# A change to a kernel

A Trainium2 kernel in raw Bass. Each change is traced through the code before it is run; then its result is given, and at the end why.

## The inputs

From the reference program:

~~~python
D_MODEL = 1024
BATCH = 1
SEQ = 512
DEPTH = 1
CHUNK = 64
Q_BLOCK = 128
EPS = 1e-6
GLA_HEADS = 4
GLA_DK = D_MODEL // 2 // GLA_HEADS
GLA_DV = D_MODEL // GLA_HEADS
GLA_GATE_RANK = 16
GLA_GATE_TEMP = 16.0
DSA_HEADS = 8
DSA_HEAD_DIM = 128
IDX_HEADS = 8
IDX_DIM = 64
TOPK_MAX = 256
N_GROUPS = 4
EXPERTS_PER_GROUP = 8
N_EXPERTS = N_GROUPS * EXPERTS_PER_GROUP
TOP_K_EXPERTS = 2
EXPERT_HIDDEN = D_MODEL // 2
GLA_QK_W = GLA_HEADS * GLA_DK
GLA_V_W = GLA_HEADS * GLA_DV
DSA_W = DSA_HEADS * DSA_HEAD_DIM
IN_SPLITS = (GLA_QK_W, GLA_QK_W, GLA_V_W, GLA_GATE_RANK, GLA_V_W,
             DSA_W, DSA_W, DSA_W, IDX_HEADS * IDX_DIM, IDX_DIM, IDX_HEADS,
             D_MODEL, D_MODEL)
IN_WIDTH = sum(IN_SPLITS)
kernel_name = "hybrid_gla_dsa_hiermoe_block"
_drawn_inputs = setup_inputs
def setup_inputs(seed: int = 0) -> dict:
    key = jax.random.key(seed)
    ks = jax.random.split(key, 24)
    f32 = jnp.float32
    L, D, F = DEPTH, D_MODEL, EXPERT_HIDDEN
    def nrm(k, shape, scale):
        return jax.random.normal(k, shape, f32) * scale
    return {
        "x": nrm(ks[0], (BATCH, SEQ, D), 1.0),
        "norm1_g": 1.0 + nrm(ks[1], (L, D), 0.05),
        "w_in": nrm(ks[2], (L, D, IN_WIDTH), D ** -0.5),
        "gla_w_a2": nrm(ks[3], (L, GLA_GATE_RANK, GLA_QK_W), GLA_GATE_RANK ** -0.5),
        "gla_b_a": nrm(ks[4], (L, GLA_QK_W), 0.02),
        "gla_norm_g": 1.0 + nrm(ks[5], (L, GLA_DV), 0.05),
        "dsa_q_norm_g": 1.0 + nrm(ks[6], (L, DSA_HEAD_DIM), 0.05),
        "dsa_k_norm_g": 1.0 + nrm(ks[7], (L, DSA_HEAD_DIM), 0.05),
        "idx_k_ln_g": 1.0 + nrm(ks[8], (L, IDX_DIM), 0.05),
        "idx_k_ln_b": nrm(ks[9], (L, IDX_DIM), 0.02),
        "w_branch_gla": nrm(ks[10], (L, GLA_V_W, D), GLA_V_W ** -0.5),
        "w_branch_dsa": nrm(ks[11], (L, DSA_W, D), DSA_W ** -0.5),
        "w_out": nrm(ks[12], (L, D, D), D ** -0.5),
        "norm2_g": 1.0 + nrm(ks[13], (L, D), 0.05),
        "w_router_group": nrm(ks[14], (L, D, N_GROUPS), D ** -0.5),
        "b_router_group": nrm(ks[15], (L, N_GROUPS), 0.01),
        "w_router_expert": nrm(ks[16], (L, D, N_EXPERTS), D ** -0.5),
        "b_router_expert": nrm(ks[17], (L, N_EXPERTS), 0.01),
        "w_exp_gate": nrm(ks[18], (L, N_EXPERTS, D, F), D ** -0.5),
        "w_exp_up": nrm(ks[19], (L, N_EXPERTS, D, F), D ** -0.5),
        "w_exp_down": nrm(ks[20], (L, N_EXPERTS, F, D), F ** -0.5),
    }
def setup_inputs(seed=0):
    import zlib
    import numpy as np
    out = dict(_drawn_inputs(seed))
    spreads = {}
    factors = {'gla_b_a': 5.175,
     'dsa_q_norm_g': 3.841,
     'dsa_k_norm_g': 3.947,
     'idx_k_ln_b': 3.817,
     'b_router_group': 31.508,
     'b_router_expert': 5.509}
    for name, (base, spread) in spreads.items():
        noise = np.random.default_rng([zlib.crc32(name.encode()), seed]).standard_normal(out[name].shape)
        drawn = base * np.exp(spread * noise) if base else spread * noise
        out[name] = __import__('jax').numpy.asarray(drawn.astype(out[name].dtype))
    for name, factor in factors.items():
        out[name] = (out[name] * factor).astype(out[name].dtype)
    return out
~~~

## The kernel

This version passes the check below. Parts that the changes do not touch are left out, as marked.

~~~python
from contextlib import ExitStack
import numpy as np
import concourse.bass as bass
from concourse import mybir
ALU = mybir.AluOpType
ACT = mybir.ActivationFunctionType
F32 = mybir.dt.float32
F32R = mybir.dt.float32r
BF16 = mybir.dt.bfloat16
I32 = mybir.dt.int32
U32 = mybir.dt.uint32
AX = mybir.AxisListType.X
P = 128
# ... lines 14 to 17 left out
TOP_E = 2
SLOTS = 64
NEG = -1.0e30
# ... lines 21 to 25 left out
    def did(self, instruction):
        instruction.then_inc(self.sem, 1)
        self.n += 1
        return self.n
    def settle(self, n=None):
        self.eng.wait_ge(self.sem, self.base + (self.n if n is None else n))
def encoder_block(nc, x, norm1_g, w_in, gla_w_a2, gla_b_a, gla_norm_g, dsa_q_norm_g, dsa_k_norm_g,
# ... lines 33 to 35 left out
    _, S, D = x.shape
    RANK = gla_w_a2.shape[1]
    DK = D // 2 // 4
    DV = gla_norm_g.shape[1]
    GH = D // DV
    HD = dsa_q_norm_g.shape[1]
    H = D // HD
    ID = idx_k_ln_g.shape[1]
    G = w_router_group.shape[2]
    NE = w_router_expert.shape[2]
# ... lines 46 to 49 left out
    T = S // P
    K = D // P
# ... lines 52 to 59 left out
    PAIRS = S * TOP_E
    MORE = (PAIRS - 1) // SLOTS
    ROWS = (NE + MORE) * SLOTS
    FIRST_MORE = NE * SLOTS
    MAX_TILES = S // SLOTS
# ... lines 65 to 72 left out
    row_token = nc.dram_tensor("row_token", (ROWS, 1), I32).ap()
# ... lines 74 to 76 left out
    with ExitStack() as ctx:
        def sem(name):
            return ctx.enter_context(nc.semaphore(name))
        def sb(name, shape, dt=F32):
            return ctx.enter_context(nc.sbuf_tensor(name, shape, dt))
# ... lines 82 to 86 left out
        bank = [ctx.enter_context(nc.psum_tensor(f"bank{i}", [P, 512], F32)) for i in range(8)]
        def piece(i, n=1, words=None, off=0):
            return arena[:, i * PIECE + off:i * PIECE + off + (words or n * PIECE - off)]
        def piece_r(i, words=PIECE, off=0):
# ... lines 91 to 99 left out
        dv = piece(6).rearrange("p (t d) -> p t d", t=T)
        gqT = piece(8, words=2048).rearrange("p (h t) -> p h t", h=GH)
        gk = piece(8, words=2048, off=2048).rearrange("p (t n) -> p t n", t=T)
        gates = [piece(i).rearrange("p (j t) -> p j t", j=K) for i in (5, 8)]
        wout_sb = [piece(i).rearrange("p (k n) -> p k n", k=K) for i in (4, 6)]
        mixT = piece(3).rearrange("p (k t) -> p k t", k=K)
        x_sb = piece(9).rearrange("p (t d) -> p t d", t=T)
        AT, BT = [piece(i).rearrange("p (k t) -> p k t", k=K) for i in (9, 10)]
        AT_lo, BT_lo = [piece_r(i).rearrange("p (k t) -> p k t", k=K) for i in (9, 10)]
        AT_hi, BT_hi = [piece_r(i).rearrange("p (k t) -> p k t", k=K) for i in (0, 7)]
        h2T = piece(9).rearrange("p (k t) -> p k t", k=K)
        xn = piece(10).rearrange("p (t d) -> p t d", t=T)
        qiT = piece(10).rearrange("p (h t) -> p h t", h=IH)
        x2 = piece(10).rearrange("p (t d) -> p t d", t=T)
        def m2(off, words):
            return work[:, off:off + words]
        SMALL = ID + 32 + IH
        wsm = m2(0, K * SMALL).rearrange("p (k n) -> p k n", k=K)
        wsm_lo = piece_r(11, K * SMALL).rearrange("p (k n) -> p k n", k=K)
        wsm_hi = piece_r(11, K * SMALL, K * SMALL).rearrange("p (k n) -> p k n", k=K)
        ki_raw, ki_cen, ki_sq = m2(832, 512), m2(1344, 512), m2(1856, 512)
        kiT = m2(2368, 512)
        relu = [m2(2880, 512), m2(832, 512)]
        wiT = m2(2880, 512)
        g_abs, g_min, g_log, g_kd = [piece(9, words=512, off=512 * i) for i in range(4)]
        wa2 = piece(9, words=GH * DK, off=2048)
        sq = [m2(0, 512), m2(512, 512)]
        rms = [m2(1024, 512), m2(1536, 512)]
        state = [piece(10, words=1024, off=1024 * i).rearrange("p (h v) -> p h v", h=GH) for i in range(2)]
        oscr = [m2(2816 + DV * i, DV) for i in range(GH)]
        gnorm = m2(3840, DV)
        prob = [m2(512 * i, 512) for i in range(3)]
        probT = [m2(1536 + 512 * i, 512) for i in range(3)]
        zrow = m2(3072, D)
        mtmp = [m2(512 * i, 512) for i in range(2)]
# ... lines 135 to 145 stand in the diff
            both = arena[:, a * PIECE:(b + 1) * PIECE]
            wgu.append((piece(a).rearrange("p (k f) -> p k f", k=K), piece(b).rearrange("p (k f) -> p k f", k=K),
                        both.rearrange("p (q w) -> p q w", w=PIECE)[:, ::(b - a), :].rearrange(
                            "p q (k f) -> p q k f", k=K)))
            wdn.append(piece(c).rearrange("p (k d) -> p k d", k=F // P))
        xg = [arena[:, 9 * PIECE + 1024 * i:9 * PIECE + 1024 * (i + 1)] for i in range(3)]
        hTe = [m2(512 * i, 512).rearrange("p (k s) -> p k s", k=K) for i in range(3)]
        silu_g, hid = m2(1536, 256), m2(1792, 256)
        hidT = m2(2048, 256).rearrange("p (c h s) -> p c h s", c=2, h=2)
        y_sb = [m2(2304 + 512 * i, 512) for i in range(3)]
        yg = [arena[:, 1024 * i:1024 * (i + 1)] for i in range(TOP_E * T)]
        ident = sb("ident", [P, P])
# ... lines 158 to 161 left out
        before = sb("before", [P, P], BF16)
        ones_b = sb("ones_b", [P, P], BF16)
# ... lines 164 to 167 left out
        bias = [bias0] + [sb(f"bias{i}", [P, (i + 1) * P]) for i in range(1, T)]
# ... lines 169 to 184 left out
        brt = sb("brt", [G + NE, 1])
        wr = sb("wr", [P, K, G + NE])
        tokid = sb("tokid", [P, T], I32)
        eio = sb("eio", [P, NE])
        gio = sb("gio", [P, NE])
        tio = sb("tio", [P, MORE])
        lg = sb("lg", [P, T, 8])
        tg = sb("tg", [P, T, G])
        v8 = sb("v8", [P, T, 8])
        i8 = sb("i8", [P, T, 8], U32)
        gid = sb("gid", [P, T])
        gw = sb("gw", [P, T])
        eid = sb("eid", [P, TOP_E, T])
        wt = sb("wt", [P, TOP_E, T])
        mask_b = sb("mask_b", [P, T, NE], BF16)
        rk = sb("rk", [P, TOP_E, T])
        rtmp = sb("rtmp", [P, TOP_E, T])
        isov = sb("isov", [P, TOP_E, T])
        rowf = sb("rowf", [P, TOP_E, T])
# ... lines 204 to 226 stand in the diff
        w_loaded = [sem(f"w_loaded{i}") for i in range(4)]
        wgu_loaded = [sem(f"wgu_loaded{i}") for i in range(3)]
        wdn_loaded = [sem(f"wdn_loaded{i}") for i in range(3)]
        xg_loaded = [sem(f"xg_loaded{i}") for i in range(3)]
        y_stored = [sem(f"y_stored{i}") for i in range(3)]
        yg_loaded = [sem(f"yg_loaded{i}") for i in range(TOP_E * T)]
        h2s_stored = [sem(f"h2s_stored{i}") for i in range(2)]
        B_IQ, B_GQ, B_GK, B_GV, B_GR, B_Q, B_DV, B_SA, B_END = 0, 1, 2, 3, 5, 7, 11, 13, 17
# ... lines 235 to 251 left out
        def _(sp):
            def load_quarter(q, src):
                sp.dma_start(quarter(w_raw, q), src).then_inc(w_loaded[q % 4], 16)
# ... lines 255 to 258 left out
            sp.wait_ge(s["wsm_zeroed"], 1)
            with nc.allow_non_contiguous_dma(reason="a few narrow columns, once"):
# ... lines 261 to 268 left out
                sp.dma_start(brt[0:G, :], b_router_group.rearrange("a p -> p a")).then_inc(small, 16)
# ... lines 270 to 330 left out
        def _(pe):
            mm, tr = nc.tensor.matmul, nc.tensor.transpose
# ... lines 333 to 504 left out
            def attend(u):
# ... lines 506 to 512 left out
                last.then_inc(s["av_done"], 1)
            pe.wait_ge(s["qk_ready"], 2 * H)
            pe.wait_ge(s["AT_ready"], 2 * T)
# ... lines 516 to 530 left out
            with pe.Fori(0, K, 2) as f:
                for j in range(2):
                    pe.wait_ge(s["f_free"], f + (j + 1))
                    for i, (src_hi, src_lo, which) in enumerate(((AT_hi, AT_lo, "AT"), (BT_hi, BT_lo, "BT"))):
                        q = Q_P + 2 * j + i
                        pe.wait_ge(s[which + "_hi_ready"], K)
                        pe.wait_ge(s["whi_ready"], f * 2 + (q + 1))
                        hi, lo = quarter(w_hi, q), quarter(w_lo, q)
                        for w, h in ((hi, src_hi), (hi, src_lo), (lo, src_hi)):
                            if h is src_lo:
                                pe.wait_ge(s[which + "_lo_ready"], K)
                            if w is lo:
                                pe.wait_ge(s["wlo_ready"], f * 2 + (q + 1))
                            for k in range(K):
                                last = mm(bank[2 * j + i][:, :], w[:, k, :], h[:, k, :],
                                          start=(w is hi and h is src_hi and k == 0), stop=(w is lo and k == K - 1))
                    last.then_inc(s["f_ready"], 1)
            def h2_transposes(t):
                pe.wait_ge(s["h2_ready"], t + 1)
                for hf in range(2):
                    if t >= 1:
                        pe.wait_ge(s["h2T_ready"], 2 * (t - 1) + hf + 1)
                    for k in range(4):
# ... lines 554 to 561 stand in the diff
                        pe.wait_ge(s["x2_ready"], 2 * (t - 2) + hf + 1)
                    for k in range(K):
                        last = mm(bank[4 + 2 * (t % 2) + hf][:, :], mixT[:, k, t * P:(t + 1) * P],
                                  wout_sb[hf][:, k, :], start=(k == 0), stop=(k == K - 1))
# ... lines 566 to 590 stand in the diff
                              ident[0:SLOTS, 0:SLOTS])
                last.then_inc(done, 1)
            def gate_up(sl, done):
                for k in range(K):
                    for hf in range(2):
                        last = mm(bank[0][hf * SLOTS:(hf + 1) * SLOTS, :], hTe[sl][:, k, :],
                                  wgu[sl][2][:, :, k, hf * HALF:(hf + 1) * HALF], start=(k == 0), stop=(k == K - 1))
                last.then_inc(done, 1)
            def hidden_transposes(done):
                for c in range(2):
                    last = tr(bank[5][:, c * P:(c + 1) * P], hid[:, c * P:(c + 1) * P], ident[:, :])
                last.then_inc(done, 1)
            def down(sl, done):
# ... lines 604 to 607 left out
                last.then_inc(done, 1)
            def run_expert(e, sl, up_round, has_next=True):
# ... lines 610 to 613 left out
                pe.wait_ge(s["he_ready"], e + 1)
# ... lines 615 to 617 left out
                pe.wait_ge(s["hid_ready"], e + 1)
                hidden_transposes(s["hidT_ps"])
                pe.wait_ge(s["hidT_ready"], e + 1)
# ... lines 621 to 645 left out
        def _(act):
            A = nc.scalar.activation
            act.wait_ge(s["eps_ready"], 1)
            for t in range(T):
                act.wait_ge(x_loaded[t], 16)
                A(xn[:, t, :], x_sb[:, t, :], ACT.Square, scale=float(D) ** -0.5,
                  accum_out=ms[:, t:t + 1]).then_inc(s["ms_ready"], 1)
# ... lines 653 to 657 left out
            done = [0]
# ... lines 659 to 733 left out
            for j in range(2 * H):
# ... lines 735 to 745 left out
                if r == 2:
                    act.wait_ge(s["o_ready"], 2 * t + 2)
                    for h in range(GH):
                        last = A(oscr[h], bank[3 + h // 2][:, (h % 2) * DV:(h % 2 + 1) * DV], ACT.Square,
                                 scale=float(DV) ** -0.5, accum_out=oms[:, t, h:h + 1])
# ... lines 751 to 762 left out
            def gate_tile(n):
                before_tile(N_SA + n)
                act.wait_ge(s["acc_ready"], N_SA + n + 1)
                A(gates[n // K][:, n % K, :], bank[n % 2][:, :], ACT.Exp, scale=-1.0)\
                    .then_inc(acc_free[n % 2], 1)
            def hi_of(dst, src, k, done_):
                A(dst[:, k, :], src[:, k, :], ACT.Copy).then_inc(s[done_], 1)
            first_free = max(u for u in range(UNITS) if gate_tiles(u)) + 1
            for u in range(UNITS + 2):
                if u < UNITS:
                    for n in gate_tiles(u):
                        gate_tile(n)
                    if u >= first_free:
                        act.wait_ge(s["acc_ready"], N_END)
# ... lines 777 to 780 left out
                    act.wait_ge(s["lmax_ready"], u + 1)
                    A(prob[u % 3][:, 0:n], prob[u % 3][:, 0:n], ACT.Exp, bias=nmx[:, u:u + 1],
                      scale=float(HD) ** -0.5, accum_out=psm[:, u:u + 1]).then_inc(s["prob_ready"], 1)
                if u >= 2:
                    v = u - 2
                    n = (v % T + 1) * P
                    act.wait_ge(s["pT_ready"], v + 1)
                    if v >= 3:
                        act.wait_ge(s["av_done"], v - 2)
                    A(probT[v % 3][:, 0:n], bank[4 + v % 2][:, 0:n], ACT.Copy).then_inc(s["pT_evicted"], 1)
                    if v % T == 0 and v >= T:
                        act.wait_ge(s["av_done"], v)
                        h = v // T - 1
                        A(BT[:, h, :], bank[6 + h % 2][:, :], ACT.Copy).then_inc(s["BT_ready"], 1)
                if u >= first_free and u - first_free < H - 2:
                    act.wait_ge(s["BT_ready"], u - first_free + 1)
                    hi_of(BT_hi, BT, u - first_free, "BT_hi_ready")
            act.wait_ge(s["av_done"], UNITS)
            A(BT[:, H - 1, :], bank[6 + (H - 1) % 2][:, :], ACT.Copy).then_inc(s["BT_ready"], 1)
            act.wait_ge(s["BT_ready"], H)
# ... lines 801 to 806 stand in the diff
                    act.wait_ge(h2s_stored[t % 2], 16 * (t // 2))
                    act.wait_ge(s["h2T_ps"], 2 * (t - 2) + 2)
                A(h2s[t % 2], x2[:, t, :], ACT.Square, scale=float(D) ** -0.5,
                  accum_out=ms[:, t:t + 1]).then_inc(s["h2_ms"], 1)
                act.wait_ge(s["h2_ms"], t + 1)
                A(ms[:, t:t + 1], ms[:, t:t + 1], ACT.Sqrt, bias=eps[:, 0:1]).then_inc(s["h2_rs"], 1)
                act.wait_ge(s["h2_ready"], t + 1)
                act.dma_start(h2_rows[t * P:(t + 1) * P, :], h2s[t % 2]).then_inc(h2s_stored[t % 2], 16)
                for hf in range(2):
# ... lines 816 to 824 stand in the diff
            A(wt[:, 1, :], wt[:, 1, :], ACT.Exp).then_inc(s["eexp_out"], 1)
            def store_y(row, sl, done):
                for hf in range(2):
                    act.dma_start(y_rows[bass.ds(row, SLOTS), hf * 512:(hf + 1) * 512],
                                  y_sb[sl][hf * SLOTS:(hf + 1) * SLOTS, :]).then_inc(done, 16)
            def run_expert(e, sl, rounds):
                act.wait_ge(s["gu_ready"], e + 1)
                A(silu_g, bank[0][:, 0:HALF], ACT.Silu).then_inc(s["silu_ready"], 1)
                act.wait_ge(s["hidT_ps"], e + 1)
                A(hidT, bank[5][:, 0:HALF].rearrange("p (c h s) -> p c h s", c=2, h=2), ACT.Copy)\
                    .then_inc(s["hidT_ready"], 1)
                act.wait_ge(s["y_ready"], e + 1)
                act.wait_ge(y_stored[sl], rounds * 32 + 32)
                A(y_sb[sl], bank[1][:, :], ACT.Copy).then_inc(s["act_s"], 1)
                act.wait_ge(s["act_s"], e + (T + 1))
# ... lines 840 to 846 left out
            with act.If(n_more > 0):
                with act.Fori(0, n_more) as t:
                    act.wait_ge(s["m_gu"], t + 1)
                    A(silu_g, bank[0][:, 0:HALF], ACT.Silu).then_inc(s["m_silu"], 1)
                    act.wait_ge(s["m_hT"], t + 1)
                    A(hidT, bank[5][:, 0:HALF].rearrange("p (c h s) -> p c h s", c=2, h=2), ACT.Copy)\
                        .then_inc(s["m_hTs"], 1)
                    act.wait_ge(s["m_y"], t + 2)
                    act.wait_ge(y_stored[2], 32 * (E3 // 3 + 1))
                    act.wait_ge(s["m_st"], t * 32 + 32)
                    A(y_sb[2], bank[1][:, :], ACT.Copy).then_inc(s["act_s"], 1)
                    act.wait_ge(s["act_s"], t + (NE + T + 1))
                    store_y(t * SLOTS + FIRST_MORE, 2, s["m_st"])
            for t in range(T):
                act.wait_ge(s["out_ready"], t + 1)
                act.dma_start(outd[:, t, :], x2[:, t, :]).then_inc(s["out_stored"], 16)
            act.wait_ge(s["out_stored"], 16 * T)
        @block.vector
        def _(dve):
            V = nc.vector
            st = Steps(dve, s["dve_s"])
# ... lines 868 to 874 left out
                V.tensor_scalar(xn[:, t, :], x_sb[:, t, :], rs[:, t:t + 1], None, ALU.mult).then_inc(s["xn_ready"], 1)
            dve.wait_ge(s["small_loaded"], 16 * SMALL_DMAS)
            dve.wait_ge(s["wsm_hi_ready"], 1)
            V.tensor_tensor(wsm_lo, wsm, wsm_hi.bitcast(F32), ALU.subtract).then_inc(s["wsm_lo_ready"], 1)
# ... lines 879 to 884 left out
            V.tensor_copy(ki_raw[0:ID, :], bank[6][0:ID, :]).then_inc(s["ki_evicted"], 1)
# ... lines 886 to 899 left out
            V.tensor_scalar(kiT[0:ID, :], kiT[0:ID, :], lngb[:, 1:2], None, ALU.add).then_inc(s["kiT_ready"], 1)
# ... lines 901 to 944 left out
                V.tensor_tensor(g_log, g_min, g_abs, ALU.subtract).then_inc(s["la_ready"], 1)
                topk_round()
                dve.wait_ge(s["kd_ready"], t + 1)
                V.tensor_tensor(gk[:, t, :], gk[:, t, :], g_kd, ALU.mult).then_inc(s["kdec_ready"], 1)
# ... lines 949 to 962 left out
                V.tensor_tensor(qk[:, j, :], qk[:, j, :], rms[j % 2], ALU.mult).then_inc(s["qk_ready"], 1)
# ... lines 964 to 1009 left out
            for u in range(UNITS + 1):
                if u < UNITS:
                    i = u % T
                    n = (i + 1) * P
                    dve.wait_ge(s["logit_ready"], u + 1)
                    if u >= 3:
                        dve.wait_ge(s["pT_ready"], u - 2)
# ... lines 1017 to 1020 left out
                    V.tensor_scalar(nmx[:, u:u + 1], mxl[:, u:u + 1], -float(HD) ** -0.5, None, ALU.mult)\
                        .then_inc(s["lmax_ready"], 1)
                if u >= 1:
                    v = u - 1
                    n = (v % T + 1) * P
                    dve.wait_ge(s["prob_ready"], v + 1)
                    st.did(V.reciprocal(prc[:, v:v + 1], psm[:, v:v + 1]))
                    st.settle()
                    V.tensor_scalar(prob[v % 3][:, 0:n], prob[v % 3][:, 0:n], prc[:, v:v + 1], None, ALU.mult)\
                        .then_inc(s["probn_ready"], 1)
# ... lines 1031 to 1035 left out
            for i in range(2):
                dve.wait_ge(acc_free[i], N_END // 2)
                dve.wait_ge(s["av_done"], UNITS)
                V.engine_nop().then_inc(s["f_free"], 1)
            sigmoid(0)
            for f in range(K):
                b0 = 2 * (f % 2)
                dve.wait_ge(s["f_ready"], f + 1)
                st.settle()
                st.did(V.tensor_tensor(mixT[:, f, :], bank[b0][:, :], gates[0][:, f, :], ALU.mult))
                V.tensor_tensor(mtmp[f % 2], bank[b0 + 1][:, :], gates[1][:, f, :], ALU.mult)\
                    .then_inc(s["f_free"], 1)
                st.settle()
                dve.wait_ge(s["f_free"], f + 3)
                V.tensor_tensor(mixT[:, f, :], mixT[:, f, :], mtmp[f % 2], ALU.add).then_inc(s["mix_ready"], 1)
                if f + 1 < K:
# ... lines 1052 to 1058 stand in the diff
                                    x2[:, t, hf * BLK:(hf + 1) * BLK], ALU.add).then_inc(s["x2_ready"], 1)
                dve.wait_ge(s["h2_rs"], t + 1)
                st.did(V.reciprocal(rs[:, t:t + 1], ms[:, t:t + 1]))
                st.settle()
# ... lines 1063 to 1108 stand in the diff
            st.did(V.tensor_scalar(wt[:, 0, :], wt[:, 1, :], 1.0, None, ALU.add))
            st.settle()
            st.did(V.tensor_tensor(gw[:, :], gw[:, :], wt[:, 0, :], ALU.mult))
            st.settle()
# ... lines 1113 to 1169 stand in the diff
                dve.wait_ge(s["silu_ready"], e + 1)
                V.tensor_tensor(hid, silu_g, bank[0][:, HALF:F], ALU.mult).then_inc(s["hid_ready"], 1)
                if has_next:
                    dve.wait_ge(s["xg_T"], e + 2)
                    evict_gathered((sl + 1) % 3, s["he_ready"])
            dve.wait_ge(s["xg_T"], 1)
            evict_gathered(0, s["he_ready"])
            with dve.Fori(0, E3 // 3) as r:
# ... lines 1178 to 1181 left out
            dve.wait_ge(s["own_ready"], 1)
            n_more = dve.value_load(own_i[0:1, MORE:MORE + 1], min_val=0, max_val=MORE)
            with dve.If(n_more > 0):
                with dve.Fori(0, n_more) as t:
                    dve.wait_ge(s["m_T"], t + 1)
# ... lines 1187 to 1189 left out
                    last.then_inc(s["m_he"], 1)
                    dve.wait_ge(s["m_silu"], t + 1)
                    V.tensor_tensor(hid, silu_g, bank[0][:, HALF:F], ALU.mult).then_inc(s["m_hid"], 1)
            for t in range(T):
                for k in range(TOP_E):
                    dve.wait_ge(yg_loaded[TOP_E * t + k], 16)
# ... lines 1196 to 1200 left out
                last.then_inc(s["out_ready"], 1)
        @block.gpsimd
        def _(pool):
            Q = nc.gpsimd
            st = Steps(pool, s["pool_s"])
# ... lines 1206 to 1208 left out
            Q.memset(eps[:, :], EPS).then_inc(s["eps_ready"], 1)
            step(Q.memset(gaT[:, :], 1.0))
            Q.memset(wsm[:, :, :], 0.0).then_inc(s["wsm_zeroed"], 1)
# ... lines 1212 to 1230 left out
            Q.memset(bias0[0:CHUNK, CHUNK:P], NEG).then_inc(s["bias_ready"], 1)
# ... lines 1232 to 1238 left out
            pool.engine_nop().then_inc(s["consts_done"], 1)
            def split_lo(first, end):
                for q in range(first, end):
                    pool.wait_ge(s["whi_ready"], q + 1)
                    Q.tensor_tensor(quarter(w_lo, q), quarter(w_raw, q), quarter(w_hi, q).bitcast(F32),
                                    ALU.subtract).then_inc(s["wlo_ready"], 1)
            tab = row_token.rearrange("(p n) a -> p (n a)", p=SLOTS)
            pool.dma_start(tab, no_token[0:SLOTS, :]).then_inc(s["table_zero"], 16)
            with nc.allow_non_contiguous_dma(reason="the routers' columns"):
                pool.dma_start(wr[:, :, G:G + NE], w_router_expert[0].rearrange("(k p) n -> p k n", p=P))\
                    .then_inc(s["wr_loaded"], 16)
            pool.wait_ge(s["xn_ready"], T)
            pool.dma_start(wa2[0:RANK, :], gla_w_a2[0]).then_inc(s["gla_loaded"], 16)
            pool.dma_start(wa2[RANK:RANK + 1, :], gla_b_a).then_inc(s["gla_loaded"], 16)
            pool.dma_start(gnorm[:, :], gla_norm_g[0].partition_broadcast(P)).then_inc(s["gla_loaded"], 16)
            split_lo(0, N_SA)
            pool.wait_ge(s["o_normed"], T)
            step(Q.memset(zrow, 0.0))
            zp = (ROWS - FIRST_MORE) // 8
            pool.dma_start(y_rows[FIRST_MORE:ROWS].rearrange("(p r) d -> p r d", r=8),
                           zrow[0:zp].unsqueeze(1).to_broadcast([zp, 8, D])).then_inc(s["rows_zeroed"], 16)
            split_lo(N_SA, Q_P + 4)
            for src, lo, hi, which in ((AT, AT_lo, AT_hi, "AT"), (BT, BT_lo, BT_hi, "BT")):
                for k in range(K):
                    pool.wait_ge(s[which + "_hi_ready"], k + 1)
                    Q.tensor_tensor(lo[:, k, :], src[:, k, :], hi[:, k, :].bitcast(F32), ALU.subtract)\
                        .then_inc(s[which + "_lo_ready"], 1)
            split_lo(Q_P + 4, Q_END)
            pool.wait_ge(s["mix_ready"], K)
# ... lines 1268 to 1280 stand in the diff
            pool.wait_ge(s["idx_loaded"], 16)
            for i in range(2):
                pool.wait_ge(h2s_stored[i], 16 * (T // 2))
            def gather(sl, tokens, done):
                pool.indirect_dma_start(
# ... lines 1286 to 1292 stand in the diff
                gather(e % 3, idx_all[:, e:e + 1], xg_loaded[e % 3])
            pool.wait_ge(s["own_ready"], 1)
# ... lines 1295 to 1300 stand in the diff
                        pool.wait_ge(s["m_T"], t)
                    pool.dma_start(idx_more[:, :], row_token[FIRST_MORE + t * SLOTS:FIRST_MORE + (t + 1) * SLOTS, :])\
                        .then_inc(s["m_idx"], 16)
                    pool.wait_ge(s["m_idx"], 16 * (t + 1))
                    gather(0, idx_more[:, :], s["m_xg"])
            with pool.If(n_more > 0):
# ... lines 1307 to 1312 stand in the diff
                        out=yg[TOP_E * t + k], out_offset=None, in_=y_rows,
                        in_offset=bass.IndirectOffsetOnAxis(ap=row_i[:, k, t:t + 1], axis=0),
                        bounds_check=ROWS - 1, oob_is_err=False).then_inc(yg_loaded[TOP_E * t + k], 16)
_NAMES = ['x', 'norm1_g', 'w_in', 'gla_w_a2', 'gla_b_a', 'gla_norm_g', 'dsa_q_norm_g', 'dsa_k_norm_g',
          'idx_k_ln_g', 'idx_k_ln_b', 'w_branch_gla', 'w_branch_dsa', 'w_out', 'norm2_g',
          'w_router_group', 'b_router_group', 'w_router_expert', 'b_router_expert',
          'w_exp_gate', 'w_exp_up', 'w_exp_down']
# ... lines 1320 to 1328 left out
    shape = arrays["x_in"].shape
# ... lines 1330 to 1333 left out
~~~

## The check

Each version is built for the chip and then run in the instruction-level simulator with its race detector on. The run must end, and the outputs must be finite and agree with the reference within bounds. A version can fail by a data race, a semaphore race, a deadlock, NaN or inf, wrong values, a read of memory that it has not written, or a refusal by the build. The simulator fills memory that was never written with NaN and refuses most reads of bytes that still belong to an earlier tile.

## Change 1, to the kernel above

~~~diff
--- before.py
+++ after.py
@@ -135,11 +135,12 @@
         h2s = [m2(1024 * i, 1024) for i in range(2)]
         g2b = m2(2048, 1024)
         lgT = m2(3072, 512)
-        le = m2(0, T * NE).rearrange("p (t e) -> p t e", t=T)
-        pen = m2(128, T * NE).rearrange("p (t e) -> p t e", t=T)
-        oh = m2(256, TOP_E * T * NE).rearrange("p (k t e) -> p k t e", k=TOP_E, t=T)
-        cnt, more, xinc, mbase = [m2(1024 + NE * i, NE) for i in range(4)]
-        own = m2(512, MORE * NE).rearrange("p (m e) -> p m e", m=MORE)
+        le = m2(3584, T * NE).rearrange("p (t e) -> p t e", t=T)
+        oh = m2(3584 + T * NE, TOP_E * T * NE).rearrange("p (k t e) -> p k t e", k=TOP_E, t=T)
+        pen = m2(3584 + 3 * T * NE, TOP_E * NE).rearrange("p (k e) -> p k e", k=TOP_E)
+        own = piece(9, words=MORE * NE, off=3072).rearrange("p (m e) -> p m e", m=MORE)
+        base_of = piece(9, words=T * NE, off=3072 + MORE * NE).rearrange("p (t e) -> p t e", t=T)
+        cnt, more, xinc, mbase = [piece(9, words=NE, off=3072 + (MORE + T + i) * NE) for i in range(4)]
         slot_pieces = [(0, 5, 8), (1, 7, 6), (2, 3, 4)]
         wgu, wdn = [], []
         for a, b, c in slot_pieces:
@@ -204,23 +205,23 @@
         tabf = sb("tabf", [P, TOP_E, T])
         row_i = sb("row_i", [P, TOP_E, T], I32)
         tab_i = sb("tab_i", [P, TOP_E, T], I32)
+        tab_more = sb("tab_more", [P, TOP_E, T], I32)
         ownf = sb("ownf", [P, MORE + 1])
         own_i = sb("own_i", [P, MORE + 1], I32)
         idx_all = sb("idx_all", [SLOTS, NE], I32)
         idx_more = sb("idx_more", [SLOTS, 1], I32)
-        names = """consts_done eps_ready small_loaded wsm_zeroed ms_ready xn_ready xT_ready hT_hi_ready hT_lo_ready wsm_hi_ready wsm_lo_ready whi_ready wlo_ready AT_hi_ready AT_lo_ready BT_hi_ready BT_lo_ready wout_loaded
-            acc_ready small_ready ki_evicted small_evicted ki_mean_ready ki_cen_ready ki_sq_ready ki_var_ready
-            kiT_ready wi_ps wi_ready qiT_ready idx_logit_ready relu_ready relu_used
-            qk_sq_ready qk_ms_ready qk_rms_ready qk_ready bias_ready
-            gv_ready a_ready a_abs a_exp la_ready suf_ready kd_ready kdec_ready ind_ready decay_ready kv_ready
-            state_ready o_ready oms_ready o_normed oT_ready AT_ready
-            logit_ready lmax_ready prob_ready probn_ready pT_ready pT_evicted av_done BT_ready
-            gates_ready f_free f_ready mix_ready x_again x_out_ready x2_ready h2_ms h2_ready h2_stored h2T_ps h2T_ready
-            lgT_ps lgT_ready lg_ps gexp_in gexp_out eexp_in eexp_out maskb_ready rank_ready tab_ready
-            table_zero scattered idx_loaded own_ready
-            wring_free xg_T he_ready gu_ready silu_ready hid_ready hidT_ps hidT_ready y_ready
-            m_w m_idx m_xg m_T m_he m_gu m_silu m_hid m_hT m_hTs m_y m_st
-            wr_loaded rows_zeroed oln_ready rs_ready ki_std_ready ors_ready h2_rs gla_loaded g2_loaded out_ready out_stored dve_s act_s pool_s""".split()
+        names = """consts_done eps_ready small_loaded wsm_zeroed ms_ready xn_ready xT_ready hT_hi_ready hT_lo_ready
+            wsm_hi_ready wsm_lo_ready whi_ready wlo_ready AT_hi_ready AT_lo_ready BT_hi_ready BT_lo_ready
+            wout_loaded acc_ready small_ready ki_evicted small_evicted ki_mean_ready ki_cen_ready ki_sq_ready
+            ki_var_ready kiT_ready wi_ps wi_ready idx_logit_ready relu_ready relu_used qk_sq_ready qk_ms_ready
+            qk_rms_ready qk_ready bias_ready a_ready a_abs a_exp la_ready suf_ready kd_ready kdec_ready
+            ind_ready decay_ready kv_ready state_ready o_ready oms_ready o_normed oT_ready AT_ready logit_ready
+            lmax_ready prob_ready probn_ready pT_ready pT_evicted av_done BT_ready f_free f_ready mix_ready
+            x_again x_out_ready x2_ready h2_ms h2_ready h2T_ps h2T_ready lgT_ps lgT_ready lg_ps gexp_in gexp_out
+            eexp_in eexp_out maskb_ready rank_ready counts_ready tab_ready rows_ready scattered_more table_zero
+            scattered idx_loaded own_ready xg_T he_ready gu_ready silu_ready hid_ready hidT_ps hidT_ready
+            y_ready m_w m_idx m_xg m_T m_he m_gu m_silu m_hid m_hT m_hTs m_y m_st wr_loaded rows_zeroed rs_ready
+            ki_std_ready ors_ready h2_rs gla_loaded g2_loaded out_ready out_stored dve_s act_s pool_s""".split()
         s = {n: sem(n) for n in names}
         acc_free = [sem(f"acc_free{i}") for i in range(2)]
         x_loaded = [sem(f"x_loaded{i}") for i in range(T)]
@@ -554,8 +555,26 @@
                         last = tr(bank[hf][:, k * P:(k + 1) * P], h2s[t % 2][:, (4 * hf + k) * P:(4 * hf + k + 1) * P],
                                   ident[:, :])
                     last.then_inc(s["h2T_ps"], 1)
+            def router_logits(t):
+                pe.wait_ge(s["h2T_ready"], 2 * t + 2)
+                for k in range(K):
+                    last = mm(bank[0][0:G + NE, 0:P], wr[:, k, :], h2T[:, k, t * P:(t + 1) * P],
+                              start=(k == 0), stop=(k == K - 1))
+                last.then_inc(s["lgT_ps"], 1)
+                pe.wait_ge(s["lgT_ready"], t + 1)
+                tr(bank[3][:, 0:G + NE], lgT[0:G + NE, t * P:(t + 1) * P],
+                   ident[0:G + NE, 0:G + NE]).then_inc(s["lg_ps"], 1)
+            def ranks(t):
+                pe.wait_ge(s["maskb_ready"], t + 1)
+                if t >= 1:
+                    pe.wait_ge(s["tab_ready"], t)
+                for j in range(t + 1):
+                    last = mm(bank[2][:, t * NE:(t + 1) * NE], (before if j == t else ones_b)[:, :],
+                              mask_b[:, j, :], start=(j == 0), stop=(j == t))
+                last.then_inc(s["rank_ready"], 1)
             pe.wait_ge(s["mix_ready"], K)
             pe.wait_ge(s["wout_loaded"], 32)
+            pe.wait_ge(s["wr_loaded"], 16)
             for t in range(T):
                 for hf in range(2):
                     if t >= 2:
@@ -566,25 +585,17 @@
                     last.then_inc(s["x_out_ready"], 1)
                 if t >= 1:
                     h2_transposes(t - 1)
+                    if t >= 2:
+                        ranks(t - 2)
+                    router_logits(t - 1)
             h2_transposes(T - 1)
-            pe.wait_ge(s["h2T_ready"], 2 * T)
-            pe.wait_ge(s["wr_loaded"], 16)
-            for k in range(K):
-                last = mm(bank[2][0:G + NE, :], wr[:, k, :], h2T[:, k, :], start=(k == 0), stop=(k == K - 1))
-            last.then_inc(s["lgT_ps"], 1)
-            pe.wait_ge(s["lgT_ready"], 1)
-            for t in range(T):
-                last = tr(bank[3][:, t * (G + NE):(t + 1) * (G + NE)], lgT[0:G + NE, t * P:(t + 1) * P],
-                          ident[0:G + NE, 0:G + NE])
-            last.then_inc(s["lg_ps"], 1)
-            pe.wait_ge(s["maskb_ready"], 1)
-            for t in range(T):
-                for j in range(t + 1):
-                    mm(bank[4][:, t * NE:(t + 1) * NE], (before if j == t else ones_b)[:, :], mask_b[:, j, :],
-                       start=(j == 0), stop=(j == t))
+            ranks(T - 2)
+            router_logits(T - 1)
+            ranks(T - 1)
             for j in range(T):
-                last = mm(bank[5][:, 0:NE], ones_b[:, :], mask_b[:, j, :], start=(j == 0), stop=(j == T - 1))
-            last.then_inc(s["rank_ready"], 1)
+                last = mm(bank[3][:, 0:NE], ones_b[:, :], mask_b[:, j, :],
+                          start=(j == 0), stop=(j == T - 1))
+            last.then_inc(s["counts_ready"], 1)
             def gather_transposes(b, done):
                 for k in range(K):
                     last = tr(bank[4][:, k * SLOTS:(k + 1) * SLOTS], xg[b][0:SLOTS, k * P:(k + 1) * P],
@@ -801,6 +812,7 @@
             for h in range(H - 2, H):
                 hi_of(BT_hi, BT, h, "BT_hi_ready")
             split_hi(Q_END - 1)
+            act.wait_ge(s["rows_zeroed"], 16)
             for t in range(T):
                 act.wait_ge(s["x2_ready"], 2 * t + 2)
                 if t >= 2:
@@ -816,9 +828,9 @@
                     act.wait_ge(s["h2T_ps"], 2 * t + hf + 1)
                     A(h2T[:, 4 * hf:4 * hf + 4, t * P:(t + 1) * P],
                       bank[hf][:, :].rearrange("p (k t) -> p k t", k=4), ACT.Copy).then_inc(s["h2T_ready"], 1)
-            act.wait_ge(s["lgT_ps"], 1)
-            act.wait_ge(s["rows_zeroed"], 16)
-            A(lgT[0:G + NE, :], bank[2][0:G + NE, :], ACT.Identity, bias=brt[:, 0:1]).then_inc(s["lgT_ready"], 1)
+                act.wait_ge(s["lgT_ps"], t + 1)
+                A(lgT[0:G + NE, t * P:(t + 1) * P], bank[0][0:G + NE, 0:P], ACT.Identity,
+                  bias=brt[:, 0:1]).then_inc(s["lgT_ready"], 1)
             act.wait_ge(s["gexp_in"], 1)
             A(tg[:, :, :], tg[:, :, :], ACT.Exp).then_inc(s["gexp_out"], 1)
             act.wait_ge(s["eexp_in"], 1)
@@ -1052,7 +1064,8 @@
                     sigmoid(f + 1)
             dve.wait_ge(s["x_again"], 16)
             dve.wait_ge(s["g2_loaded"], 16)
-            for t in range(T):
+            dve.wait_ge(s["rows_zeroed"], 16)
+            def add_and_norm(t):
                 for hf in range(2):
                     dve.wait_ge(s["x_out_ready"], 2 * t + hf + 1)
                     V.tensor_tensor(x2[:, t, hf * BLK:(hf + 1) * BLK], bank[4 + 2 * (t % 2) + hf][:, :],
@@ -1063,46 +1076,100 @@
                 dve.wait_ge(s["x2_ready"], 2 * t + 2)
                 V.scalar_tensor_tensor(h2s[t % 2], x2[:, t, :], rs[:, t:t + 1], g2b, ALU.mult, ALU.mult)\
                     .then_inc(s["h2_ready"], 1)
-            dve.wait_ge(s["lg_ps"], 1)
-            for i in range(2):
-                dve.wait_ge(h2s_stored[i], 16 * (T // 2))
-            lps = bank[3][:, 0:T * (G + NE)].rearrange("p (t n) -> p t n", t=T)
+            def choose(t):
+                logits_ = bank[3][:, 0:G + NE]
+                dve.wait_ge(s["lg_ps"], t + 1)
+                st.did(V.tensor_copy(lg[:, t, 0:G], logits_[:, 0:G]))
+                st.did(V.tensor_copy(le[:, t, :], logits_[:, G:G + NE]))
+                st.settle()
+                st.did(V.max(v8[:, t, :], lg[:, t, :]))
+                st.settle()
+                st.did(V.max_index(i8[:, t, :], v8[:, t, :], lg[:, t, :]))
+                st.did(V.tensor_scalar(tg[:, t, :], lg[:, t, 0:G], v8[:, t, 0:1], None, ALU.subtract))
+                st.settle()
+                st.did(V.tensor_copy(gid[:, t:t + 1], i8[:, t, 0:1]))
+                st.settle()
+                st.did(V.tensor_scalar(pen[:, 0, :], gio[:, :], gid[:, t:t + 1], NEG, ALU.not_equal, ALU.mult))
+                st.settle()
+                st.did(V.tensor_tensor(le[:, t, :], le[:, t, :], pen[:, 0, :], ALU.add))
+                st.settle()
+                st.did(V.max(v8[:, t, :], le[:, t, :]))
+                st.settle()
+                st.did(V.max_index(i8[:, t, :], v8[:, t, :], le[:, t, :]))
+                st.settle()
+                st.did(V.tensor_copy(eid[:, :, t], i8[:, t, 0:TOP_E]))
+                st.settle()
+                for k in range(TOP_E):
+                    st.did(V.tensor_scalar(oh[:, k, t, :], eio[:, :], eid[:, k, t:t + 1], None, ALU.is_equal))
+                st.settle()
+                V.tensor_tensor(mask_b[:, t, :], oh[:, 0, t, :], oh[:, 1, t, :], ALU.add)\
+                    .then_inc(s["maskb_ready"], 1)
+                st.did(V.tensor_tensor(wt[:, 1, t:t + 1], v8[:, t, 1:2], v8[:, t, 0:1], ALU.subtract))
+            def place(t):
+                dve.wait_ge(s["rank_ready"], t + 1)
+                for k in range(TOP_E):
+                    st.did(V.tensor_tensor_reduce(out=pen[:, k, :], in0=bank[2][:, t * NE:(t + 1) * NE],
+                                                  in1=oh[:, k, t, :], scale=1.0, scalar=0.0, op0=ALU.mult, op1=ALU.add,
+                                                  accum_out=rk[:, k, t:t + 1]))
+                st.settle()
+                st.did(V.scalar_tensor_tensor(tabf[:, :, t], rk[:, :, t], float(NE), eid[:, :, t], ALU.mult, ALU.add))
+                st.settle()
+                V.tensor_copy(tab_i[:, :, t], tabf[:, :, t]).then_inc(s["tab_ready"], 1)
             st.did(V.memset(lg[:, :, :], NEG))
-            st.settle()
-            st.did(V.tensor_copy(lg[:, :, 0:G], lps[:, :, 0:G]))
-            st.did(V.tensor_copy(le[:, :, :], lps[:, :, G:G + NE]))
-            st.settle()
             for t in range(T):
-                st.did(V.max(v8[:, t, :], lg[:, t, :]))
-            st.settle()
-            for t in range(T):
-                st.did(V.max_index(i8[:, t, :], v8[:, t, :], lg[:, t, :]))
-            V.tensor_tensor(tg[:, :, :], lg[:, :, 0:G], v8[:, :, 0:1].to_broadcast([P, T, G]), ALU.subtract)\
-                .then_inc(s["gexp_in"], 1)
-            st.settle()
-            st.did(V.tensor_copy(gid[:, :], i8[:, :, 0]))
-            st.settle()
-            for t in range(T):
-                st.did(V.tensor_scalar(pen[:, t, :], gio[:, :], gid[:, t:t + 1], NEG, ALU.not_equal, ALU.mult))
-            st.settle()
-            st.did(V.tensor_tensor(le[:, :, :], le[:, :, :], pen[:, :, :], ALU.add))
-            st.settle()
-            dve.wait_ge(s["gexp_in"], 1)
-            for t in range(T):
-                st.did(V.max(v8[:, t, :], le[:, t, :]))
-            st.settle()
-            for t in range(T):
-                st.did(V.max_index(i8[:, t, :], v8[:, t, :], le[:, t, :]))
-            V.tensor_tensor(wt[:, 1, :], v8[:, :, 1], v8[:, :, 0], ALU.subtract).then_inc(s["eexp_in"], 1)
-            st.settle()
+                add_and_norm(t)
+                if t >= 2:
+                    place(t - 2)
+                if t >= 1:
+                    choose(t - 1)
+            place(T - 2)
+            choose(T - 1)
+            place(T - 1)
+            st.settle()
+            V.engine_nop().then_inc(s["gexp_in"], 1)
+            V.engine_nop().then_inc(s["eexp_in"], 1)
+            dve.wait_ge(s["counts_ready"], 1)
+            st.did(V.tensor_copy(cnt, bank[3][:, 0:NE]))
+            st.settle()
+            st.did(V.tensor_scalar(more, cnt, float(SLOTS), None, ALU.is_gt))
+            for m in range(2, MAX_TILES):
+                st.settle()
+                st.did(V.scalar_tensor_tensor(more, cnt, float(SLOTS * m), more, ALU.is_gt, ALU.add))
+            st.did(V.memset(mbase, 1.0))
+            st.settle()
+            st.did(V.tensor_tensor_scan(xinc, mbase, more, 0.0, ALU.mult, ALU.add))
+            st.settle()
+            st.did(V.tensor_tensor(more, xinc, more, ALU.subtract))
+            st.did(V.tensor_tensor(own[:, :, :], xinc.unsqueeze(1).to_broadcast([P, MORE, NE]),
+                                   tio[:, :].unsqueeze(2).to_broadcast([P, MORE, NE]), ALU.is_le))
+            st.did(V.tensor_copy(ownf[:, MORE:MORE + 1], xinc[:, NE - 1:NE]))
+            st.settle()
+            st.did(V.tensor_scalar(mbase, more, float(SLOTS), float(FIRST_MORE - SLOTS), ALU.mult, ALU.add))
+            st.did(V.reduce_sum(ownf[:, 0:MORE], own[:, :, :], AX))
+            st.settle()
+            st.did(V.tensor_scalar(ownf[:, 0:MORE], ownf[:, 0:MORE], float(NE - 1), None, ALU.min))
+            st.settle()
+            V.tensor_copy(own_i[:, :], ownf[:, :]).then_inc(s["own_ready"], 1)
             for k in range(TOP_E):
-                st.did(V.tensor_copy(eid[:, k, :], i8[:, :, k]))
-            st.settle()
-            for k in range(TOP_E):
-                for t in range(T):
-                    st.did(V.tensor_scalar(oh[:, k, t, :], eio[:, :], eid[:, k, t:t + 1], None, ALU.is_equal))
-            st.settle()
-            V.tensor_tensor(mask_b[:, :, :], oh[:, 0], oh[:, 1], ALU.add).then_inc(s["maskb_ready"], 1)
+                st.did(V.tensor_tensor(base_of[:, :, :], oh[:, k], mbase.unsqueeze(1).to_broadcast([P, T, NE]),
+                                       ALU.mult))
+                st.settle()
+                st.did(V.reduce_sum(rtmp[:, k, :], base_of[:, :, :], AX))
+                st.settle()
+            st.did(V.tensor_scalar(isov[:, :, :], rk[:, :, :], float(SLOTS), None, ALU.is_ge))
+            st.did(V.scalar_tensor_tensor(rowf[:, :, :], eid[:, :, :], float(SLOTS), rk[:, :, :], ALU.mult, ALU.add))
+            st.did(V.tensor_tensor(rtmp[:, :, :], rtmp[:, :, :], rk[:, :, :], ALU.add))
+            st.settle()
+            st.did(V.tensor_tensor(oh[:, :, :, 0], rtmp[:, :, :], rowf[:, :, :], ALU.subtract))
+            st.did(V.scalar_tensor_tensor(tabf[:, :, :], rtmp[:, :, :], -float(ROWS), isov[:, :, :], ALU.add, ALU.mult))
+            st.settle()
+            st.did(V.tensor_tensor(oh[:, :, :, 0], oh[:, :, :, 0], isov[:, :, :], ALU.mult))
+            st.did(V.tensor_scalar(tabf[:, :, :], tabf[:, :, :], float(ROWS), None, ALU.add))
+            st.settle()
+            st.did(V.tensor_tensor(rowf[:, :, :], rowf[:, :, :], oh[:, :, :, 0], ALU.add))
+            st.did(V.tensor_copy(tab_more[:, :, :], tabf[:, :, :]))
+            st.settle()
+            V.tensor_copy(row_i[:, :, :], rowf[:, :, :]).then_inc(s["rows_ready"], 1)
             dve.wait_ge(s["gexp_out"], 1)
             st.did(V.reduce_sum(gw[:, :], tg[:, :, :], AX))
             dve.wait_ge(s["eexp_out"], 1)
@@ -1113,57 +1180,7 @@
             st.did(V.reciprocal(wt[:, 0, :], gw[:, :]))
             st.settle()
             st.did(V.tensor_tensor(wt[:, 1, :], wt[:, 1, :], wt[:, 0, :], ALU.mult))
-            dve.wait_ge(s["rank_ready"], 1)
-            st.did(V.tensor_copy(cnt[:, :], bank[5][:, 0:NE]))
-            st.settle()
-            st.did(V.tensor_scalar(more[:, :], cnt[:, :], float(SLOTS), None, ALU.is_gt))
-            for m in range(2, MAX_TILES):
-                st.settle()
-                st.did(V.scalar_tensor_tensor(more[:, :], cnt[:, :], float(SLOTS * m), more[:, :], ALU.is_gt, ALU.add))
-            st.did(V.memset(mbase[:, :], 1.0))
-            st.settle()
-            st.did(V.tensor_tensor_scan(xinc[:, :], mbase[:, :], more[:, :], 0.0, ALU.mult, ALU.add))
-            st.settle()
-            st.did(V.tensor_tensor(more[:, :], xinc[:, :], more[:, :], ALU.subtract))
-            st.settle()
-            st.did(V.tensor_scalar(mbase[:, :], more[:, :], float(SLOTS), float(FIRST_MORE - SLOTS), ALU.mult, ALU.add))
-            rank = bank[4][:, 0:T * NE].rearrange("p (t e) -> p t e", t=T)
-            for k in range(TOP_E):
-                st.did(V.tensor_tensor(pen[:, :, :], oh[:, k], rank, ALU.mult))
-                st.settle()
-                st.did(V.reduce_sum(rk[:, k, :], pen[:, :, :], AX))
-                st.settle()
-                st.did(V.tensor_tensor(pen[:, :, :], oh[:, k], mbase[:, :].unsqueeze(1).to_broadcast([P, T, NE]),
-                                       ALU.mult))
-                st.settle()
-                st.did(V.reduce_sum(rtmp[:, k, :], pen[:, :, :], AX))
-                st.settle()
-            st.did(V.tensor_scalar(isov[:, :, :], rk[:, :, :], float(SLOTS), None, ALU.is_ge))
-            st.did(V.scalar_tensor_tensor(rowf[:, :, :], eid[:, :, :], float(SLOTS), rk[:, :, :], ALU.mult, ALU.add))
-            st.did(V.scalar_tensor_tensor(tabf[:, :, :], rk[:, :, :], float(NE), eid[:, :, :], ALU.mult, ALU.add))
-            st.did(V.tensor_tensor(rtmp[:, :, :], rtmp[:, :, :], rk[:, :, :], ALU.add))
-            st.settle()
-            for dst, src in ((row_i, rowf), (tab_i, tabf)):
-                st.did(V.tensor_tensor(oh[:, :, :, 0], rtmp[:, :, :], src[:, :, :], ALU.subtract))
-                st.settle()
-                st.did(V.tensor_tensor(oh[:, :, :, 0], oh[:, :, :, 0], isov[:, :, :], ALU.mult))
-                st.settle()
-                st.did(V.tensor_tensor(src[:, :, :], src[:, :, :], oh[:, :, :, 0], ALU.add))
-                st.settle()
-                last = V.tensor_copy(dst[:, :, :], src[:, :, :])
-                if dst is tab_i:
-                    last.then_inc(s["tab_ready"], 1)
-                else:
-                    st.did(last)
-            st.did(V.tensor_tensor(own[:, :, :], xinc[:, :].unsqueeze(1).to_broadcast([P, MORE, NE]),
-                                   tio[:, :].unsqueeze(2).to_broadcast([P, MORE, NE]), ALU.is_le))
-            st.settle()
-            st.did(V.reduce_sum(ownf[:, 0:MORE], own[:, :, :], AX))
-            st.did(V.tensor_copy(ownf[:, MORE:MORE + 1], xinc[:, NE - 1:NE]))
-            st.settle()
-            st.did(V.tensor_scalar(ownf[:, 0:MORE], ownf[:, 0:MORE], float(NE - 1), None, ALU.min))
-            st.settle()
-            V.tensor_copy(own_i[:, :], ownf[:, :]).then_inc(s["own_ready"], 1)
+            st.settle()
             def evict_gathered(sl, done):
                 V.tensor_copy(hTe[sl], bank[4][:, :].rearrange("p (k s) -> p k s", k=K)).then_inc(done, 1)
             def run_expert(e, sl, has_next=True):
@@ -1268,13 +1285,15 @@
             pool.wait_ge(s["rows_zeroed"], 16)
             pool.dma_start(g2b, norm2_g[0].partition_broadcast(P)).then_inc(s["g2_loaded"], 16)
             pool.wait_ge(s["table_zero"], 16)
-            pool.wait_ge(s["tab_ready"], 1)
-            for k in range(TOP_E):
-                for t in range(T):
-                    pool.indirect_dma_start(
-                        out=row_token, out_offset=bass.IndirectOffsetOnAxis(ap=tab_i[:, k, t:t + 1], axis=0),
-                        in_=tokid[:, t:t + 1], in_offset=None, bounds_check=ROWS - 1, oob_is_err=False)\
-                        .then_inc(s["scattered"], 16)
+            def scatter(entries, k, t, end, done):
+                pool.indirect_dma_start(
+                    out=row_token, out_offset=bass.IndirectOffsetOnAxis(ap=entries[:, k, t:t + 1], axis=0),
+                    in_=tokid[:, t:t + 1], in_offset=None, bounds_check=end - 1, oob_is_err=False)\
+                    .then_inc(done, 16)
+            for t in range(T):
+                pool.wait_ge(s["tab_ready"], t + 1)
+                for k in range(TOP_E):
+                    scatter(tab_i, k, t, FIRST_MORE, s["scattered"])
             pool.wait_ge(s["scattered"], 16 * TOP_E * T)
             pool.dma_start(idx_all[:, :], row_token[0:FIRST_MORE].rearrange("(r e) a -> r (e a)", e=NE))\
                 .then_inc(s["idx_loaded"], 16)
@@ -1286,7 +1305,7 @@
                     out=xg[sl][0:SLOTS, :], out_offset=None, in_=h2_rows,
                     in_offset=bass.IndirectOffsetOnAxis(ap=tokens, axis=0),
                     bounds_check=S - 1, oob_is_err=False).then_inc(done, 16)
-            pool.wait_ge(s["lgT_ready"], 1)
+            pool.wait_ge(s["lgT_ready"], T)
             for e in range(NE):
                 if e >= 3:
                     pool.wait_ge(s["xg_T"], e - 2)
@@ -1295,6 +1314,11 @@
             n_more = pool.value_load(own_i[0:1, MORE:MORE + 1], min_val=0, max_val=MORE)
             with pool.If(n_more > 0):
                 pool.wait_ge(s["xg_T"], NE)
+                pool.wait_ge(s["rows_ready"], 1)
+                for t in range(T):
+                    for k in range(TOP_E):
+                        scatter(tab_more, k, t, ROWS, s["scattered_more"])
+                pool.wait_ge(s["scattered_more"], 16 * TOP_E * T)
             for t in range(MORE):
                 with pool.If(n_more > t):
                     if t >= 1:
@@ -1307,6 +1331,7 @@
                 pool.wait_ge(s["m_st"], n_more * 32 + 32)
             for sl in range(3):
                 pool.wait_ge(y_stored[sl], 32 * (1 + E3 // 3 + (1 if sl < NE % 3 else 0)))
+            pool.wait_ge(s["rows_ready"], 1)
             for t in range(T):
                 for k in range(TOP_E):
                     pool.indirect_dma_start(
~~~

### Trace

1. The diff, hunk by hunk.
   - Views: `le`, `oh`, `pen` move to `work` 3584 and up; `own`, `base_of`, `cnt`, `more`, `xinc`, `mbase` move to `piece(9)` from offset 3072.
   - Buffers and names: `tab_more` is added; `counts_ready`, `rows_ready`, `scattered_more` are added; `qiT_ready`, `gv_ready`, `gates_ready`, `h2_stored`, `wring_free`, `oln_ready` go.
   - PE: per-tile `router_logits` (banks 0 and 3) and `ranks` (bank 2); counts go to bank 3.
   - ACT: `lgT` per tile from bank 0; the `rows_zeroed` wait moves earlier.
   - DVE: `add_and_norm`, `choose`, `place`, then counts, `own`, rows.
   - Pool: `scatter` per tile, a second scatter under `n_more > 0`, and waits on `lgT_ready` T and `rows_ready`.

2. Space. T=4, NE=32, MORE=1023//64=15. `le` is 3584..3712, `oh` 3712..3968, `pen` 3968..4032; `gnorm` already reaches 4096. In piece 9, `own` is 3072..3552, `base_of` 3552..3680, the four vectors 3680..3808. `h2T` holds 8*512=4096 words there, so it fits. `xg` takes 0..3072 of piece 9, so it is disjoint.

3. Do the new `work` views hit live data? `zrow` is 3072..4096 and is the source of a pool DMA; both DVE and ACT now run `wait_ge(s["rows_zeroed"], 16)` first. `h2s` ends at 2048 and `g2b` at 3072, so dropping DVE's `h2s_stored` waits exposes neither. `hTe` does reuse `h2s`, but `gather` comes after pool's waits on both `h2s_stored`, and `evict_gathered` follows the gather through `xg_T`. `y_sb[2]` is 3328..3840, over `le` and part of `oh`; ACT writes it after `y_ready`, which needs DVE's `he_ready`, issued after all routing steps and a settle. Closed.

4. Do the piece 9 vectors overwrite `h2T` (k=6,7) too early? The first write, `cnt`, waits `counts_ready`; PE increments it after `router_logits(3)`, whose matmuls read `h2T`. The Trainium skill's tensor engine page says matmuls start and complete in program order. ACT's last write of `h2T` was waited for by `h2T_ready` 8. Pool gathers wait `lgT_ready` 4, so all logits matmuls have ended. Closed.

5. Bank 0. `router_logits(t)` waits `h2T_ready` 2t+2, so ACT has emptied bank 0. ACT then reads `bank[0][0:36, 0:128]`; PE waits `lgT_ready` t+1 inside the same helper, before any later transpose into bank 0. The final expert `gate_up` also follows `lgT_ready` 4. Closed.

6. Bank 3. Transposes for tile t+1 must follow `choose(t)`'s two copies. PE order is router(0); ranks(0), router(1); ranks(1), router(2); ranks(2), router(3); ranks(3), counts. Each ranks(t) waits `maskb_ready` t+1, and `choose(t)` settles its bank reads before `mask_b`. Counts follow `maskb_ready` 4. No simultaneous access by two engines.

7. Bank 2. ranks(0) follows `mix_ready` 8, so the f stage has released it. ranks(t) waits `tab_ready` t, which comes after the settled PSUM reads of place(t-1). `start=True` clears bits over the whole bank, but earlier slices are finished groups, and place(t-1) has read its slice. Each group runs j=0..t with start only at j=0. For t=3 that is ones, ones, ones, before: the same sum as before.

8. Is there a cycle? DVE: add0; add1, choose0; add2, place0, choose1; add3, place1, choose2; place2; choose3; place3. add1 needs `h2_rs` 2, so ACT must pass `lgT_ps` 1: PE gives it after out1 and h2T(0). add2 needs ACT past `lgT_ps` 2: router(1) follows ranks(0), which needs `maskb_ready` 1 from choose0, already issued. add3 needs `lgT_ps` 3: router(2) follows ranks(1), needing `maskb_ready` 2 and `tab_ready` 1, both before add3. place2 needs ranks(2): `maskb_ready` 3 and `tab_ready` 2 are earlier, and h2T(3) has `h2_ready` 4. choose3 needs router(3), right after ranks(2). place3 needs ranks(3): `maskb_ready` 4, `tab_ready` 3. No cycle. out(2) needs `x2_ready` 1 and 2, out(3) needs up to 4; both are earlier.

9. DVE same-engine hazards. The `lg` memset has no settle of its own, but the settle inside `add_and_norm(0)` covers it before choose0. `v8` and `i8` are rewritten only after settled readers. `pen[:, 0, :]` alternates between choose and place, each use settled. `oh` is settled before the mask, and its later column-0 rewrite follows the reads settled in the `base_of` loop.

10. `V.tensor_copy(tab_i[:, :, t], tabf[:, :, t])` increments `tab_ready`, not `dve_s`; does the later whole `tabf` write overtake its t=3 read? `counts_ready` covers only `tab_ready` 3. The next counted instruction is the `cnt` copy, settled at once, and many settled steps precede the write. The VectorE queue is strict FIFO and the Trainium skill's vector page has an instruction drain the pipe before the next starts; a completed later instruction therefore covers this read. Closed.

11. Exp inputs: `tg` and `wt[:, 1, t]` are counted; the settle after place(3) precedes both `engine_nop` increments. ACT waits them, and DVE waits both outputs. A settle now ends the weight chain, so `wt` is complete before its final use.

12. Operands of `tensor_tensor_reduce`: in0 is PSUM, in1 SBUF, output and accumulator SBUF fp32. One PSUM tensor input is allowed on VectorE. The printed lines show no other use of the call, so its exact signature is a small risk. `eid[:, :, t]` from `i8[:, t, 0:2]` is [128,2] both sides. All SBUF inputs start at partition 0, so no quadrant mismatch.

13. Values. First scatter: entry rank*32+e. Rank 63, expert 31 gives 2047, bound 2047; rank 64 gives at least 2048 and is dropped by `oob_is_err=False`. Second scatter: `(rtmp-ROWS)*isov+ROWS` gives rtmp for overflow and ROWS otherwise, dropped by bound ROWS-1. rtmp for rank 64 is base+FIRST_MORE-64+64, the first extra slot. `row_i` keeps e*64+rank or rtmp. These match the removed formulas where they are read.

14. Is the table ordered? `table_zero` precedes the first scatter; 8 scatters reach `scattered` 128 before `idx_all` loads, and `idx_loaded` is waited before the second set. `rows_ready` follows a settle over `tab_more`; `scattered_more` 128 precedes any `idx_more` load. With `n_more` = 0 none is read. The final gathers now wait `rows_ready`, replacing the cover once given by `own_ready`.

15. Left out: SP's waits before refilling pieces 3, 4, 6, and whether any unseen line uses a deleted name or treats `lgT_ps` 1 as "all tiles done". The verdict does not rest on them.

16. Weighing: no printed step fails. The riskiest new access is the reuse of bank 3 across tiles and for counts, closed by `pe.wait_ge(s["maskb_ready"], t + 1)` ahead of each next write. Residual risk lies in the reduce call and unseen waits. The version is expected to pass.

Verdict before the run: it passes the check (chance of passing: 82 in 100).

### Result

The version passed the check.

## Why change 1 passed

A near version failed with a data race:

~~~text
PsumBankConflict: PSUM bank conflict (core 0): DVE READ(bank3) and the earlier PE WRITE(bank3) both use PSUM bank 3, partitions 0-31, and nothing orders them: the earlier instruction is PE instruction #3185 and engine DVE is only synchronized with PE instructions through #3184.
Prior Instruction I-3797 :  PE Matmult wait:S[lgT_ready]>=2 out=[dt.float32@bank3_set+36:[[512, 128], [1, 36]]] in=[dt.float32@ident_set:[[128, 36], [1, 36]], dt.float32@work_set+3200:[[4096, 36], [1, 128]]] start_tensor_calc=True stop_tensor_calc=True is_transpose=True tile_size=(64, 128) tile_position=(0, 0)  update:S[lg_ps]++1
[cut]
~~~

From that version to this one (the hunks that bear on the fault; 4 others are left out):

~~~diff
--- before.py
+++ after.py
@@ -111,5 +111,4 @@
         xn = piece(10).rearrange("p (t d) -> p t d", t=T)
         qiT = piece(10).rearrange("p (h t) -> p h t", h=IH)
-        C_RANK, C_COUNT = T * (G + NE), T * (G + NE) + T * NE
         x2 = piece(10).rearrange("p (t d) -> p t d", t=T)
         def m2(off, words):
@@ -560,14 +559,16 @@
                 pe.wait_ge(s["h2T_ready"], 2 * t + 2)
                 for k in range(K):
-                    last = mm(bank[2][0:G + NE, t * P:(t + 1) * P], wr[:, k, :], h2T[:, k, t * P:(t + 1) * P],
+                    last = mm(bank[0][0:G + NE, 0:P], wr[:, k, :], h2T[:, k, t * P:(t + 1) * P],
                               start=(k == 0), stop=(k == K - 1))
                 last.then_inc(s["lgT_ps"], 1)
                 pe.wait_ge(s["lgT_ready"], t + 1)
-                tr(bank[3][:, t * (G + NE):(t + 1) * (G + NE)], lgT[0:G + NE, t * P:(t + 1) * P],
+                tr(bank[3][:, 0:G + NE], lgT[0:G + NE, t * P:(t + 1) * P],
                    ident[0:G + NE, 0:G + NE]).then_inc(s["lg_ps"], 1)
             def ranks(t):
                 pe.wait_ge(s["maskb_ready"], t + 1)
+                if t >= 1:
+                    pe.wait_ge(s["tab_ready"], t)
                 for j in range(t + 1):
-                    last = mm(bank[3][:, C_RANK + t * NE:C_RANK + (t + 1) * NE], (before if j == t else ones_b)[:, :],
+                    last = mm(bank[2][:, t * NE:(t + 1) * NE], (before if j == t else ones_b)[:, :],
                               mask_b[:, j, :], start=(j == 0), stop=(j == t))
                 last.then_inc(s["rank_ready"], 1)
@@ -1108,5 +1109,5 @@
                 dve.wait_ge(s["rank_ready"], t + 1)
                 for k in range(TOP_E):
-                    st.did(V.tensor_tensor_reduce(out=pen[:, k, :], in0=bank[3][:, C_RANK + t * NE:C_RANK + (t + 1) * NE],
+                    st.did(V.tensor_tensor_reduce(out=pen[:, k, :], in0=bank[2][:, t * NE:(t + 1) * NE],
                                                   in1=oh[:, k, t, :], scale=1.0, scalar=0.0, op0=ALU.mult, op1=ALU.add,
                                                   accum_out=rk[:, k, t:t + 1]))
~~~

The rule, from the message and the PSUM page, is that two engines may not touch one bank and quadrant unordered, even at different columns. The weak point is `place(t)`, where DVE reads ranks after only `rank_ready` t+1 while PE goes on to `router_logits(t + 1)`.

In the near version ranks sat at `C_RANK` in bank 3, beside the transposed logits. The message names the PE transpose into `bank3_set+36`, tile 1, update `lg_ps`. The DVE reader's line is cut; it is likely `place(0)`. It runs after `add_and_norm(2)`, whose `h2_rs` wait goes through ACT's `lgT_ps` 2, so DVE knows the logits matmul but not the transpose after it. This fits "only synchronized with PE instructions through #3184", with the transpose at #3185.

Here `place` reads `bank[2]`, the transpose writes `bank[3]`, and the logits matmul writes `bank[0]`, so PE's work on the next logits never enters the bank being reduced. The next write to bank 2, `ranks(t + 1)`, waits `tab_ready` t+1, which follows a settle over `place(t)`. Bank 3 is rewritten only after `pe.wait_ge(s["maskb_ready"], t + 1)`, behind the settled logit copies. Bank 0 takes the logits matmul only after `h2T_ready`, and the next transposes only after `lgT_ready`.

On a chip. No chip run of this version is shown, and a pass in the simulator leaves that open.

The trace in hindsight. The forecast was right. Steps 5 to 7 decided it: taken bank by bank, they close each reuse with `h2T_ready`, `lgT_ready`, `maskb_ready` and `tab_ready`.

Step 10 is false where it says the vector page "has an instruction drain the pipe before the next starts": that page adds that a next op that is not held starts earlier. Its conclusion stands on the settled steps between the `tab_i` copy and the later `tabf` write.

The pass settles step 12's doubt about the `tensor_tensor_reduce` signature for build and simulator. It also settles step 15's doubts about deleted names and unseen waits for this run. Step 15 alone lists left-out lines, and no verdict was drawn from them.

To carry over. When a phase is interleaved tile by tile, list for each PSUM bank every PE write that can follow the increment the reader waits for. Put a result still being read in a different bank from the next tile's writes, or order those writes behind the read; separate columns of one bank are not enough.
